# A change to a kernel

A Trainium2 kernel in Tile. Each change is traced through the code before it is run; then its result is given, and at the end why.

## The inputs

From the reference program:

~~~python
D_MODEL = 1024
BATCH = 1
SEQ = 2048
DEPTH = 1
ATTN_HEADS = 4
ATTN_HEAD_DIM = 64
ATTN_V_DIM = 2 * ATTN_HEAD_DIM
ATTN_WIDTH = ATTN_HEADS * ATTN_V_DIM
QK_COLS = ATTN_HEADS * 2 * ATTN_HEAD_DIM
Q_BLOCK = 128
CONV_CHANNELS = D_MODEL // 2
CONV_WIDTH = 31
N_BRANCHES = 2
IN_COLS = 2 * QK_COLS + ATTN_WIDTH + 2 * CONV_CHANNELS + N_BRANCHES * D_MODEL
N_GROUPS = 4
EXPERTS_PER_GROUP = 8
N_EXPERTS = N_GROUPS * EXPERTS_PER_GROUP
EXPERT_FF = D_MODEL // 2
TOP_K = 2
MOE_BLOCK = 128
PLE_DIM = 256
EPS = 1e-6
kernel_name = "hybrid_diffattn_conformer_hmoe_block"
~~~

The reference program's inputs, by name, type and shape:

~~~text
x: float32 [1, 2048, 1024]
p: float32 [1, 1, 2048, 256]
norm_mix: float32 [1, 1024]
w_in: float32 [1, 1024, 4608]
b_conv_in: float32 [1, 1024]
b_gate: float32 [1, 2048]
q_norm: float32 [1, 2, 64]
k_norm: float32 [1, 2, 64]
lambda_q1: float32 [1, 64]
lambda_k1: float32 [1, 64]
lambda_q2: float32 [1, 64]
lambda_k2: float32 [1, 64]
subln: float32 [1, 128]
w_attn_out: float32 [1, 512, 1024]
conv_w: float32 [1, 31, 512]
conv_b: float32 [1, 512]
conv_ln_g: float32 [1, 512]
conv_ln_b: float32 [1, 512]
w_conv_out: float32 [1, 512, 1024]
b_conv_out: float32 [1, 1024]
w_o: float32 [1, 1024, 1024]
norm_ffn: float32 [1, 1024]
w_router_group: float32 [1, 1024, 4]
b_router_group: float32 [1, 4]
w_router_expert: float32 [1, 1024, 32]
b_router_expert: float32 [1, 32]
w1: float32 [1, 32, 1024, 512]
w3: float32 [1, 32, 1024, 512]
w2: float32 [1, 32, 512, 1024]
norm_ple: float32 [1, 1024]
w_ple_gate: float32 [1, 1024, 1024]
b_ple_gate: float32 [1, 1024]
w_ple_proj: float32 [1, 256, 1024]
~~~

## The kernel

This version passes the check below. Parts that the changes do not touch are left out, as marked.

~~~python
import math
from contextlib import ExitStack
import numpy as np
import concourse.bass as bass
import concourse.tile as tile
from concourse import mybir
F32 = mybir.dt.float32
F32R = mybir.dt.float32r
BF16 = mybir.dt.bfloat16
I32 = mybir.dt.int32
AF = mybir.ActivationFunctionType
ALU = mybir.AluOpType
AX = mybir.AxisListType
PSUM = bass.MemoryType.PSUM
DRAM = bass.MemoryType.DRAM
P = 128
S = 2048
D = 1024
NT = S // P
NK = D // P
H = 4
HD = 64
C = 512
CW = 31
EPS = 1e-6
LAM_INIT = 0.8 - 0.6 * math.exp(0.0)
NE = 32
NG = 4
EPG = 8
FF = 512
HALF = 1024
HT = HALF // P
NSTAT = 2 * NE
NBLK = NSTAT + 48
PADS = 64
PV = {}
# ... lines 37 to 43 left out
NPV = _o
def f32(ap):
    return ap.bitcast(F32)
class K:
    def __init__(self, tc, A, out, stop=None):
        self.tc, self.nc, self.A, self.out = tc, tc.nc, A, out
        self.stop = stop
    def split(self, hi, lo, x, lo_eng=None):
        nc = self.nc
        nc.scalar.activation(hi, x, AF.Copy)
        (lo_eng or nc.vector).tensor_tensor(lo, x, f32(hi), ALU.subtract)
    def mm3(self, ps, lh, ll, rh, rl, start, stop):
        nc = self.nc
        nc.tensor.matmul(ps, lh, rh, start=start, stop=False)
        nc.tensor.matmul(ps, lh, rl, start=False, stop=False)
        nc.tensor.matmul(ps, ll, rh, start=False, stop=stop)
    def pv(self, name, j=0, n=1):
        a = PV[name][0] + j
        return self.pvt[:, a : a + n]
    def build(self):
        tc, nc = self.tc, self.nc
        with ExitStack() as ctx:
            cp = ctx.enter_context(tc.tile_pool(name="const", bufs=1))
            self.dr = ctx.enter_context(tc.tile_pool(name="scratch", bufs=1, space=DRAM))
            self.consts(cp)
            dr = self.dr
            self.QH = dr.tile([H, P, S], F32R, name="QH")
            self.QL = dr.tile([H, P, S], F32R, name="QL")
            self.KH = dr.tile([H, P, S], F32R, name="KH")
            self.KL = dr.tile([H, P, S], F32R, name="KL")
            self.V = dr.tile([H, P, NT, 2, P], F32R, name="V")
            self.G = dr.tile([16, P, S], F32, name="G")
            self.AT = dr.tile([4, P, S], F32, name="AT")
            self.HD = dr.tile([S, D], F32, name="HD")
            self.T = dr.tile([S + PADS, D], F32, name="T")
            self.Y = dr.tile([2 * (S + PADS), D], F32, name="Y")
            self.ctx = ctx
            self.CT = dr.tile([4, P, S], F32, name="CT")
            for st in ("mix", "keep", "attn", "merge", "route", "moe", "ple"):
                getattr(self, st)()
                if self.stop == st:
                    break
    def keep(self):
        cp = self.ctx.enter_context(self.tc.tile_pool(name="keep", bufs=1))
        self.L = cp.tile([P, NT, NG + NE], F32, name="L")
        self.wt = cp.tile([P, NT, 2], F32, name="wt")
        self.dst = cp.tile([P, NBLK], I32, name="dst")
        self.idx = cp.tile([P, NBLK], I32, name="idx")
        self.cnt = cp.tile([1, NE], I32, name="cnt")
        self.nov = cp.tile([1, NE], I32, name="nov")
        self.ovb = cp.tile([1, NE], I32, name="ovb")
    def consts(self, cp):
        nc, A = self.nc, self.A
        self.pvt = cp.tile([P, NPV], F32, name="pvt")
        nc.sync.dma_start(self.pvt, A["pv"])
        self.bc = cp.tile([P, 36 + 4 * HD], F32, name="bc")
        nc.sync.dma_start(self.bc, A["bc"])
        self.tokm = cp.tile([P, 2 * NT + 1], F32, name="tokm")
        nc.sync.dma_start(self.tokm, A["tokm"])
        cst = cp.tile([P, 4, P], F32, name="cst")
        nc.sync.dma_start(cst, A["cst"])
        self.ident = cst[:, 0, :]
        self.maskb = cp.tile([P, P], BF16, name="maskb")
        nc.vector.tensor_copy(self.maskb, cst[:, 1, :])
        self.identb = cp.tile([P, P], BF16, name="identb")
        nc.vector.tensor_copy(self.identb, cst[:, 0, :])
        self.trib = cp.tile([P, P], BF16, name="trib")
        nc.vector.tensor_copy(self.trib, cst[:, 2, :])
        self.iota = cst[:, 3, :]
        self.onesb = cp.tile([P, P], BF16, name="onesb")
        nc.vector.memset(self.onesb, 1.0)
        self.ones1 = cp.tile([P, 1], F32, name="ones1")
        nc.vector.memset(self.ones1, 1.0)
        self.eps = cp.tile([P, 1], F32, name="eps")
        nc.vector.memset(self.eps, EPS)
        self.qg8 = cp.tile([P, 1], F32, name="qg8")
        nc.vector.tensor_scalar_mul(self.qg8, self.pv("qg"), 1.0 / math.sqrt(HD))
        self.zero = cp.tile([P, P], F32, name="zero")
        nc.vector.memset(self.zero, 0.0)
    def rstd(self, pool, ss, shape, n, tag, bufs=None):
        nc = self.nc
        std = pool.tile(shape, F32, name=tag + "_std", tag=tag + "_std", bufs=bufs)
        nc.scalar.activation(std, ss, AF.Sqrt, bias=self.eps, scale=1.0 / n)
        nc.vector.reciprocal(std, std)
        return std
    def mix(self):
        tc, nc, A = self.tc, self.nc, self.A
        with ExitStack() as ctx:
            up = ctx.enter_context(tc.tile_pool(name="u", bufs=1))
            wp = ctx.enter_context(tc.tile_pool(name="w", bufs=4))
            sp = ctx.enter_context(tc.tile_pool(name="sp", bufs=2))
            cvp = ctx.enter_context(tc.tile_pool(name="cv", bufs=1))
            pp = ctx.enter_context(tc.tile_pool(name="pp", bufs=4, space=PSUM))
            px = ctx.enter_context(tc.tile_pool(name="px", bufs=4, space=PSUM))
            self.up, self.sp, self.pp, self.px, self.cvp = up, sp, pp, px, cvp
            self.avg512 = cvp.tile([P, P], F32, name="avg512")
            nc.vector.memset(self.avg512, 1.0 / C)
            self.halo = cvp.tile([P, 4, CW - 1], F32, name="halo")
            def weights(src, cols):
                hs, ls = [], []
                for q in range(2):
                    raw = wp.tile([P, 4, 384], F32, name="wraw", tag="wraw", bufs=2)[:, :, :cols]
                    nc.sync.dma_start(raw, src[q])
                    wh = wp.tile([P, 4, 384], F32R, name="wh", tag="wh")[:, :, :cols]
                    wl = wp.tile([P, 4, 384], F32R, name="wl", tag="wl")[:, :, :cols]
                    self.split(wh, wl, raw)
                    hs += [wh[:, i, :] for i in range(4)]
                    ls += [wl[:, i, :] for i in range(4)]
                return hs, ls
            steps = []
            for hf in range(2):
                steps += [("conv", hf, j) for j in range(4)] + [("head", hf, h) for h in range(H)]
                steps += [("gate", hf, j) for j in range(8)]
            def fetch(st):
                kind, _, j = st
                if kind == "head":
                    return weights(A["wqkv"][j], 384)
                return weights(A["wcg"][j + (4 if kind == "gate" else 0)], 256)
            u, stats, w, self.taps = None, None, None, []
            for i, st in enumerate(steps):
                kind, hf, j = st
                t0 = hf * HALF
                if kind == "conv" and j == 0:
                    u = self.mix_u(t0)
                    co = cvp.tile([P, 4, HALF], F32, name="co", tag="co")
                if w is None:
                    w = fetch(st)
                nw = fetch(steps[i + 1]) if i + 1 < len(steps) else None
                getattr(self, "mix_" + kind)(j, t0, w, u, *([co] if kind == "conv" else []))
                w = nw
                if kind == "gate" and j == 6:
                    self.pump(1000)
                    self.mix_ln(co, t0)
    def pump(self, n):
        for f in self.taps[:n]:
            f()
        self.taps = self.taps[n:]
    def mix_u(self, t0):
        nc, A, sp, px = self.nc, self.A, self.sp, self.px
        uh = [self.up.tile([P, HALF], F32R, name=f"uh{k}", tag=f"uh{k}") for k in range(NK)]
        ul = [self.up.tile([P, HALF], F32R, name=f"ul{k}", tag=f"ul{k}") for k in range(NK)]
        for n in range(2):
            ss = sp.tile([P, 4], F32, name="ss", tag="ss")
            a = t0 + n * 512
            for t in range(4):
                xt = sp.tile([P, D], F32, name="xt", tag="xt")
                nc.sync.dma_start(xt, A["x"][a + t * P : a + (t + 1) * P, :])
                nc.scalar.activation(xt, xt, AF.Square, accum_out=ss[:, t : t + 1])
            r = self.rstd(sp, ss, [P, 4], D, "u")
            R = px.tile([P, 512], F32, name="R", tag="px")
# ... lines 194 to 198 left out
            for k in range(NK):
                xT = sp.tile([P, 512], F32, name="xT", tag="xT")
                nc.sync.dma_start(xT, A["xT"][k * P : (k + 1) * P, a : a + 512])
                nc.vector.scalar_tensor_tensor(xT, xT, self.pv("g_mix", k), R, ALU.mult, ALU.mult)
                self.split(uh[k][:, s], ul[k][:, s], xT, nc.gpsimd if k % 3 == 2 else nc.vector)
        return uh, ul
    def channel_major(self, w, u, c, n):
        ps = self.pp.tile([P, 512], F32, name="ps", tag="ps")
        cs, ns = slice(c * P, (c + 1) * P), slice(n * 512, (n + 1) * 512)
        for k in range(NK):
            self.mm3(ps, w[0][k][:, cs], w[1][k][:, cs], u[0][k][:, ns], u[1][k][:, ns], k == 0, k == NK - 1)
        return ps
    def mix_conv(self, j, t0, w, u, co):
        nc, sp = self.nc, self.sp
        cb = sp.tile([P, CW - 1 + HALF], F32, name="cb", tag="cb", bufs=3)
# ... lines 214 to 217 left out
        for n in range(2):
            pg = self.channel_major(w, u, 1, n)
            pa = self.channel_major(w, u, 0, n)
            sg = sp.tile([P, 512], F32, name="sg", tag="sg", bufs=3)
# ... lines 222 to 228 left out
        def tap(i):
            wi = self.pvt[:, cw + i : cw + i + 1]
            if i == 0:
                nc.vector.tensor_scalar(acc, cb[:, 0:HALF], wi, self.pv("conv_b", j), ALU.mult, ALU.add)
            else:
                nc.vector.scalar_tensor_tensor(acc, cb[:, i : i + HALF], wi, acc, ALU.mult, ALU.add)
        self.taps += [lambda i=i: tap(i) for i in range(CW)]
        self.pump(8)
    def mix_gate(self, j, t0, w, u):
        nc, sp = self.nc, self.sp
        for c in range(2):
            for n in range(2):
                ps = self.channel_major(w, u, c, n)
                sg = sp.tile([P, 512], F32, name="sg", tag="sg", bufs=3)
                nc.scalar.activation(sg, ps, AF.Sigmoid, bias=self.pv("b_gate", 2 * j + c))
                nc.scalar.dma_start(self.G[2 * j + c, :, t0 + n * 512 : t0 + (n + 1) * 512], sg)
                self.pump(2)
    def mix_head(self, h, t0, w, u):
        nc, sp, px = self.nc, self.sp, self.px
        (wh, wl), (uh, ul) = w, u
        for g in range(2):
            qk = sp.tile([P, 4, 256], F32, name="qk", tag="qk")
            ss = sp.tile([P, 4, 4], F32, name="qkss", tag="qkss")
            vt = sp.tile([P, 4, 2, P], F32R, name="vt", tag="vt")
            for i in range(4):
                ps = self.pp.tile([P, 512], F32, name="ps", tag="ps")[:, :384]
# ... lines 255 to 258 left out
                sq = sp.tile([P, 256], F32, name="sq", tag="sq")
# ... lines 260 to 267 left out
            tq = px.tile([P, 512], F32, name="tq", tag="px")
            tk = px.tile([P, 512], F32, name="tk", tag="px")
            for i in range(4):
                qn = sp.tile([P, 256], F32, name="qn", tag="qn")
# ... lines 272 to 280 left out
            for ps, gain, DH, DL in ((tq, self.qg8, self.QH, self.QL), (tk, self.pv("kg"), self.KH, self.KL)):
                hi = sp.tile([P, 512], F32R, name="qhi", tag="qhi")
                lo = sp.tile([P, 512], F32R, name="qlo", tag="qlo")
# ... lines 284 to 287 left out
    def mix_ln(self, co, t0):
        nc, sp, px = self.nc, self.sp, self.px
        for n in range(2):
            s = slice(n * 512, (n + 1) * 512)
            pm = px.tile([P, 512], F32, name="pm", tag="px")
            for j in range(4):
                nc.tensor.matmul(pm, self.avg512, co[:, j, s], start=j == 0, stop=j == 3)
            pvar = px.tile([P, 512], F32, name="pvar", tag="px")
            for j in range(4):
                nc.vector.tensor_tensor(co[:, j, s], co[:, j, s], pm, ALU.subtract)
                sq = sp.tile([P, 512], F32, name="lnsq", tag="sg", bufs=3)
# ... lines 299 to 301 left out
            for j in range(4):
                y = sp.tile([P, 512], F32, name="lny", tag="sg", bufs=3)
# ... lines 304 to 306 left out
    def attn(self):
        tc, nc = self.tc, self.nc
        with ExitStack() as ctx:
            kp = ctx.enter_context(tc.tile_pool(name="kv", bufs=2))
            ap = ctx.enter_context(tc.tile_pool(name="ap", bufs=4))
            sp = ctx.enter_context(tc.tile_pool(name="asp", bufs=2))
            pS = ctx.enter_context(tc.tile_pool(name="pS", bufs=2, space=PSUM))
            pT = ctx.enter_context(tc.tile_pool(name="pT", bufs=2, space=PSUM))
            pO = ctx.enter_context(tc.tile_pool(name="pO", bufs=1, space=PSUM))
            self.ap_, self.asp, self.pS, self.pT, self.pO = ap, sp, pS, pT, pO
            neglam = sp.tile([P, 1], F32, name="neglam", bufs=1)
            pr = sp.tile([P, 2, HD], F32, name="lampr", bufs=1)
            lam2 = sp.tile([P, 2], F32, name="lam2", bufs=1)
# ... lines 320 to 326 left out
            sub8 = sp.tile([P, 1], F32, name="sub8", bufs=1)
            nc.vector.tensor_scalar_mul(sub8, self.pv("subln"), 1.0 - LAM_INIT)
            todo = None
            for h in range(H):
                Kt = kp.tile([P, 2, S], F32R, name="Kt", tag="K")
                Vt = kp.tile([P, NT, 2, P], F32R, name="Vt", tag="V")
# ... lines 333 to 337 left out
                O = sp.tile([P, S], F32, name="O", tag="O")
                pst = pO.tile([P, NT], F32, name="pst", tag="st")
                for hf in range(2):
                    Qt = kp.tile([P, 4, HALF], F32R, name="Qt", tag="Q")
# ... lines 342 to 353 left out
    def attn_norm(self, h, O, pst, sub8):
        nc = self.nc
        r = self.rstd(self.asp, pst, [P, NT], P, "sub")
        for g in range(4):
            R = self.pT.tile([P, 512], F32, name="aR", tag="tp")
# ... lines 359 to 366 left out
    def attn_probs(self, g, q0, Qt, Kt):
        nc, sp = self.nc, self.asp
        nch = (2 * g + 4) // 4
        nm = sp.tile([P, 2, 2, 4], F32, name="nm", tag="nm")
        sums = sp.tile([P, 2, 2, 4], F32, name="sums", tag="sums")
        ps_ = []
        for qi in range(2):
            i = 2 * g + qi
            pr = self.ap_.tile([P, 2, S], F32, name="pr", tag="pr")
            ps_.append(pr)
            for c in range(nch):
                w = min(4, i + 1 - 4 * c) * P
                n = max(w, 256)
                sc = self.pS.tile([P, 2, 512], F32, name="sc", tag="sc")
# ... lines 381 to 394 left out
        s = sp.tile([P, 2, 2, 4], F32, name="s", tag="s")
        tot = sp.tile([P, 2, 2], F32, name="tot", tag="tot")
        if nch > 1:
            f = sp.tile([P, 2, 2, 4], F32, name="f", tag="f")
# ... lines 399 to 421 left out
    def attn_out(self, g, ps_, Vt, O, pst):
        nc, sp = self.nc, self.asp
        po = self.pO.tile([P, 256], F32, name="po", tag="po")
        for b in range(g + 1):
            tp = self.pT.tile([P, 2, 256], F32, name="tp", tag="tp")
# ... lines 427 to 431 left out
            ah = sp.tile([P, 2, 256], F32R, name="ah", tag="ah", bufs=3)
            al = sp.tile([P, 2, 256], F32R, name="al", tag="al", bufs=3)
# ... lines 434 to 438 left out
        sq = sp.tile([P, 256], F32, name="asq", tag="asq")
# ... lines 440 to 442 left out
    def merge(self):
        tc, nc, A = self.tc, self.nc, self.A
        with ExitStack() as ctx:
            wp = ctx.enter_context(tc.tile_pool(name="mw", bufs=3))
            mp = ctx.enter_context(tc.tile_pool(name="mm", bufs=1))
            sp = ctx.enter_context(tc.tile_pool(name="msp", bufs=2))
            pp = ctx.enter_context(tc.tile_pool(name="mpp", bufs=4, space=PSUM))
            px = ctx.enter_context(tc.tile_pool(name="mpx", bufs=2, space=PSUM))
            pr = ctx.enter_context(tc.tile_pool(name="mpr", bufs=1, space=PSUM))
            gffn = mp.tile([P, D], F32, name="gffn")
            nc.sync.dma_start(gffn, A["g_ffn"])
            wr = mp.tile([P, NK, 36], F32, name="wr")
# ... lines 455 to 458 left out
            def fetch(i):
                q, s = steps[i]
                raw = wp.tile([P, 2048], F32, name="mraw", tag="mraw", bufs=2)
                nc.sync.dma_start(raw, A["wac"][s] if s < 4 else A["wo"][s - 4])
                wh = wp.tile([P, 2048], F32R, name="mwh", tag="mwh")
                wl = wp.tile([P, 2048], F32R, name="mwl", tag="mwl")
                self.split(wh, wl, raw)
                return wh, wl
            def branch(src, q, tag):
                hi = mp.tile([P, 4, 512], F32R, name=tag + "h", tag=tag + "h")
                lo = mp.tile([P, 4, 512], F32R, name=tag + "l", tag=tag + "l")
                for j in range(4):
                    raw = sp.tile([P, 512], F32, name="braw", tag="braw", bufs=3)
                    nc.sync.dma_start(raw, src[j, :, q * 512 : (q + 1) * 512])
                    self.split(hi[:, j, :], lo[:, j, :], raw)
                return hi, lo
            w = fetch(0)
            bq = [branch(self.AT, 0, "ba"), branch(self.CT, 0, "bc")]
            for i, (q, st) in enumerate(steps):
                cur = w
                if i + 1 < len(steps):
                    w = fetch(i + 1)
                if st == 0:
                    br = bq
                    mh = mp.tile([P, NK, 512], F32R, name="mh", tag="mh")
                    ml = mp.tile([P, NK, 512], F32R, name="ml", tag="ml")
                    hq = mp.tile([P, 4, D], F32, name="hq", tag="hq", bufs=2)
# ... lines 486 to 488 left out
                if st < 4:
                    wh, wl = (x.rearrange("p (j m k c) -> p j m k c", j=2, m=2, k=4) for x in cur)
                    for jj in range(2):
                        j = st * 2 + jj
                        ga = sp.tile([P, 2, 512], F32, name="ga", tag="ga")
# ... lines 494 to 496 left out
                        for m in range(2):
                            ps = pp.tile([P, 512], F32, name="mps", tag="mps")
# ... lines 499 to 504 left out
                        nc.vector.scalar_tensor_tensor(ga[:, 1, :], y[1], self.pv("b_co", j), ga[:, 1, :], ALU.add, ALU.mult)
                        nc.gpsimd.tensor_tensor(ga[:, 0, :], ga[:, 0, :], ga[:, 1, :], ALU.add)
                        self.split(mh[:, j, :], ml[:, j, :], ga[:, 0, :])
                    if st == 3 and q < 3:
                        bq = [branch(self.AT, q + 1, "ba"), branch(self.CT, q + 1, "bc")]
                else:
                    cc = st - 4
                    wh, wl = (x.rearrange("p (k c) -> p k c", k=NK) for x in cur)
                    for t in range(4):
                        ps = pp.tile([P, 512], F32, name="mps", tag="mps")[:, :256]
# ... lines 515 to 521 left out
    def merge_tail(self, q, hq, gffn, wr, sp, px, pr):
        nc = self.nc
        ss = sp.tile([P, 4], F32, name="hss", tag="hss")
        for t in range(4):
            a = q * 512 + t * P
            junk = sp.tile([P, D], F32, name="tt", tag="tt")
# ... lines 528 to 530 left out
        for t in range(4):
            a = q * 512 + t * P
            tt = sp.tile([P, D], F32, name="tt", tag="tt")
            nc.vector.scalar_tensor_tensor(tt, hq[:, t, :], r[:, t : t + 1], gffn, ALU.mult, ALU.mult)
            nc.scalar.dma_start(self.T[a : a + P, :], tt)
            tT = sp.tile([P, NK, P], F32, name="tT", tag="tT")
            for g in range(2):
                ps = px.tile([P, 512], F32, name="tps", tag="tps")
# ... lines 539 to 541 left out
            lp = pr.tile([P, 36], F32, name="lp", tag="lp")
            for k in range(NK):
                nc.tensor.matmul(lp, tT[:, k, :], wr[:, k, :], start=k == 0, stop=k == NK - 1)
            nc.vector.tensor_tensor(self.L[:, q * 4 + t, :], lp, self.bc[:, :36], ALU.add)
    def route(self):
        tc, nc = self.tc, self.nc
        V = nc.vector
        with ExitStack() as ctx:
            rp = ctx.enter_context(tc.tile_pool(name="rt", bufs=1))
            pp = ctx.enter_context(tc.tile_pool(name="rps", bufs=1, space=PSUM))
            n = 0
            def new(*shape, dt=F32):
                nonlocal n
                n += 1
                return rp.tile([P, *shape], dt, name=f"r{n}")
            def bc(ap, shape, axis):
                return ap.unsqueeze(axis).to_broadcast([P, *shape])
            def first(vals, top, k):
                eq, c, o = new(NT, k), new(NT, k), new(NT, k)
                V.tensor_tensor(eq, vals, bc(top, (NT, k), 2), ALU.is_equal)
                io = bc(self.iota[:, :k], (NT, k), 1)
                V.tensor_scalar(c, eq, -64.0, 64.0, ALU.mult, ALU.add)
                V.tensor_tensor(c, c, io, ALU.add)
                i = new(NT)
                V.tensor_reduce(i, c, AX.X, ALU.min)
                V.tensor_tensor(o, io, bc(i, (NT, k), 2), ALU.is_equal)
                return o
            L = self.L
            gl, el = L[:, :, :NG], L[:, :, NG:].rearrange("p t (g e) -> p t g e", g=NG)
            gmax, gsum = new(NT), new(NT)
            V.tensor_reduce(gmax, gl, AX.X, ALU.max)
            ge = new(NT, NG)
            V.tensor_tensor(ge, gl, bc(gmax, (NT, NG), 2), ALU.subtract)
            nc.scalar.activation(ge, ge, AF.Exp)
            V.tensor_reduce(gsum, ge, AX.X, ALU.add)
            og = first(gl, gmax, NG)
            gate = new(NT)
            gp = new(NT, NG)
            V.reciprocal(gsum, gsum)
            V.tensor_tensor(gp, ge, bc(gsum, (NT, NG), 2), ALU.mult)
            V.tensor_tensor(gp, gp, og, ALU.mult)
            V.tensor_reduce(gate, gp, AX.X, ALU.add)
            es = new(NT, NG, EPG)
            V.tensor_tensor(es, el, bc(og, (NT, NG, EPG), 3), ALU.mult)
            ev = new(NT, EPG)
            V.tensor_reduce(ev, es.rearrange("p t g e -> p t e g"), AX.X, ALU.add)
            emax, esum = new(NT), new(NT)
            V.tensor_reduce(emax, ev, AX.X, ALU.max)
            V.tensor_tensor(ev, ev, bc(emax, (NT, EPG), 2), ALU.subtract)
            nc.scalar.activation(ev, ev, AF.Exp)
            V.tensor_reduce(esum, ev, AX.X, ALU.add)
            V.reciprocal(esum, esum)
            V.tensor_tensor(ev, ev, bc(esum, (NT, EPG), 2), ALU.mult)
            p1, p2, ps = new(NT), new(NT), new(NT)
            V.tensor_reduce(p1, ev, AX.X, ALU.max)
            o1 = first(ev, p1, EPG)
            ev2 = new(NT, EPG)
            V.scalar_tensor_tensor(ev2, o1, -2.0, ev, ALU.mult, ALU.add)
            V.tensor_reduce(p2, ev2, AX.X, ALU.max)
            o2 = first(ev2, p2, EPG)
            V.tensor_tensor(ps, p1, p2, ALU.add)
# ... lines 603 to 606 left out
            E = []
            for o in (o1, o2):
                e = new(NT, NG, EPG)
                V.tensor_tensor(e, bc(og, (NT, NG, EPG), 3), bc(o, (NT, NG, EPG), 2), ALU.mult)
                E.append(e.rearrange("p t g e -> p t (g e)"))
            Sb = new(NT, NE, dt=BF16)
            V.tensor_tensor(Sb, E[0], E[1], ALU.add)
            pre = pp.tile([P, NT, NE], F32, name="pre")
            tot = pp.tile([P, NT, NE], F32, name="tot")
            nc.tensor.matmul(pre, self.trib, Sb, start=True, stop=True)
            nc.tensor.matmul(tot, self.onesb, Sb, start=True, stop=True)
            base = new(NT + 1, NE)
            V.memset(base[:, 0, :], 0.0)
            for t in range(NT):
                V.tensor_tensor(base[:, t + 1, :], base[:, t, :], tot[:, t, :], ALU.add)
            pos = new(NT, NE)
            V.tensor_tensor(pos, base[:, :NT, :], pre, ALU.add)
            cnt = base[:, NT, :]
            V.tensor_copy(self.cnt, cnt[:1, :])
            nbi, nb = new(NE, dt=I32), new(NE)
            V.tensor_scalar_add(nb, cnt, float(P - 1))
            V.tensor_copy(nbi, nb)
            V.tensor_single_scalar(nbi, nbi, 7, ALU.arith_shift_right)
            V.tensor_copy(self.nov, nbi[:1, :])
            V.tensor_copy(nb, nbi)
            V.tensor_scalar(nb, nb, -2.0, 0.0, ALU.add, ALU.max)
            a, b = new(NE), new(NE)
            V.memset(a[:, :1], 0.0)
            V.tensor_copy(a[:, 1:], nb[:, : NE - 1])
            d = 1
            while d < NE:
                V.tensor_copy(b[:, :d], a[:, :d])
                V.tensor_tensor(b[:, d:], a[:, d:], a[:, : NE - d], ALU.add)
                a, b = b, a
                d *= 2
            V.tensor_copy(self.ovb, a[:1, :])
            pk, ek, ok = new(NT, 2), new(NT, 2), new(NT, 2)
            for k in range(2):
                for dst, src in ((pk, pos), (ek, bc(self.iota[:, :NE], (NT, NE), 1)), (ok, bc(a, (NT, NE), 1))):
                    tmp = new(NT, NE)
                    V.tensor_tensor(tmp, E[k], src, ALU.mult)
                    V.tensor_reduce(dst[:, :, k], tmp, AX.X, ALU.add)
            pi, bi, mi = new(NT, 2, dt=I32), new(NT, 2, dt=I32), new(NT, 2, dt=I32)
            V.tensor_copy(pi, pk)
            V.tensor_single_scalar(bi, pi, 7, ALU.arith_shift_right)
            V.tensor_single_scalar(mi, pi, 127, ALU.bitwise_and)
            bf, mf, blk, i2 = new(NT, 2), new(NT, 2), new(NT, 2), new(NT, 2)
            V.tensor_copy(bf, bi)
            V.tensor_copy(mf, mi)
            V.tensor_single_scalar(i2, bf, 2.0, ALU.is_ge)
            V.scalar_tensor_tensor(blk, ek, 2.0, bf, ALU.mult, ALU.add)
            V.scalar_tensor_tensor(ok, ek, -2.0, ok, ALU.mult, ALU.add)
            V.tensor_scalar_add(ok, ok, float(NSTAT - 2))
            V.tensor_tensor(ok, ok, i2, ALU.mult)
            V.tensor_tensor(blk, blk, ok, ALU.add)
            pi_ = pp.tile([P, NBLK], F32, name="pidx")
            for t in range(NT):
                for k in range(2):
                    oh = rp.tile([P, P], F32, name="oh", tag="oh", bufs=4)
                    V.tensor_scalar(oh, self.iota, mf[:, t, k : k + 1], None, ALU.is_equal)
                    ob = rp.tile([P, NBLK], F32, name="ob", tag="ob", bufs=4)
                    V.tensor_scalar(ob, self.iota[:, :NBLK], blk[:, t, k : k + 1], self.tokm[:, 2 * t + k : 2 * t + k + 1], ALU.is_equal, ALU.mult)
                    i = 2 * t + k
                    nc.tensor.matmul(pi_, oh, ob, start=i == 0, stop=i == 2 * NT - 1)
            free = new(NBLK)
            V.tensor_scalar(free, pi_, 0.0, self.tokm[:, 2 * NT :], ALU.is_ge, ALU.mult)
            V.scalar_tensor_tensor(self.dst, pi_, 2.0 * S, free, ALU.add, ALU.add)
            V.tensor_single_scalar(self.idx, self.dst, 1, ALU.arith_shift_right)
    def moe(self):
        tc, nc, A = self.tc, self.nc, self.A
        ET = mybir.EngineType
        ctx = self.ctx
        self.wp = ctx.enter_context(tc.tile_pool(name="ew", bufs=8))
        self.ep = ctx.enter_context(tc.tile_pool(name="ep", bufs=2))
        self.eu = ctx.enter_context(tc.tile_pool(name="eu", bufs=4, space=PSUM))
        self.et = ctx.enter_context(tc.tile_pool(name="et", bufs=2, space=PSUM))
        self.ed = ctx.enter_context(tc.tile_pool(name="ed", bufs=2, space=PSUM))
        engines = [ET.PE, ET.Activation, ET.DVE, ET.Pool, ET.SP]
        col = lambda t, b: t[:, b : b + 1]
        w = [self.chunk(A["w13"][0, c]) for c in range(4)] + [self.chunk(A["w2"][0, c]) for c in range(2)]
        xs0, xs1 = self.gather(col(self.idx, 0)), self.gather(col(self.idx, 1))
        xt = self.turned(xs0)
        xs0 = self.gather(col(self.idx, 2))
        for e in range(NE):
            nw = []
            if e + 1 < NE:
                nw = [self.chunk(A["w13"][e + 1, c]) for c in range(2)]
            def early():
                nonlocal xs1, xt1
                xt1 = self.turned(xs1)
                if e + 1 < NE:
                    xs1 = self.gather(col(self.idx, 2 * e + 3))
            def late():
                nonlocal xs0, xt
                if e + 1 < NE:
                    xt = self.turned(xs0)
                if e + 2 < NE:
                    xs0 = self.gather(col(self.idx, 2 * e + 4))
            xt1 = None
            self.block(w, xt, col(self.dst, 2 * e), early, late)
            n = nc.values_load(self.cnt[0:1, e : e + 1], engines=engines, min_val=0, max_val=S)
            with tc.If(n > P):
                self.block(w, xt1, col(self.dst, 2 * e + 1))
                with tc.If(n > 2 * P):
                    nb = nc.values_load(self.nov[0:1, e : e + 1], engines=engines, min_val=0, max_val=NT)
                    ob = nc.values_load(self.ovb[0:1, e : e + 1], engines=engines, min_val=0, max_val=32)
                    with tc.For_i(2, nb, 1) as i:
                        b = ob + i + (NSTAT - 2)
                        ix = self.ep.tile([P, 1], I32, name="ix", tag="ix")
                        nc.gpsimd.tensor_copy(ix, self.idx[:, bass.ds(b, 1)])
                        dx = self.ep.tile([P, 1], I32, name="dx", tag="dx")
                        nc.gpsimd.tensor_copy(dx, self.dst[:, bass.ds(b, 1)])
                        self.block(w, self.turned(self.gather(ix, "y"), xt1), dx)
            if e + 1 < NE:
                nw += [self.chunk(A["w13"][e + 1, c]) for c in range(2, 4)] + [self.chunk(A["w2"][e + 1, c]) for c in range(2)]
            w = nw
    def chunk(self, src, lo_eng=None):
        nc = self.nc
        raw = self.wp.tile([P, 2048], F32, name="eraw", tag="eraw", bufs=2)
        nc.sync.dma_start(raw, src)
        wh = self.wp.tile([P, 2048], F32R, name="ewh", tag="ewh")
        wl = self.wp.tile([P, 2048], F32R, name="ewl", tag="ewl")
        for i in range(2):
            c = slice(i * 1024, (i + 1) * 1024)
            self.split(wh[:, c], wl[:, c], raw[:, c], lo_eng)
        return wh, wl
    def gather(self, idx, tag="xs"):
        xs = self.ep.tile([P, D], F32, name="xs", tag=tag, bufs=3)
        self.nc.gpsimd.indirect_dma_start(
            out=xs, out_offset=None, in_=self.T[:, :], in_offset=bass.IndirectOffsetOnAxis(ap=idx, axis=0)
        )
        return xs
    def turned(self, x, into=None):
        nc = self.nc
        if into is None:
            into = tuple(self.ep.tile([P, NK, P], F32R, name=n, tag=n) for n in ("xh", "xl"))
        xh, xl = into
        for g in range(2):
            ps = self.et.tile([P, 512], F32, name="tps", tag="et")
            for k in range(4):
                c = g * 4 + k
                nc.tensor.transpose(ps[:, k * P : (k + 1) * P], x[:, c * P : (c + 1) * P], self.ident)
            s = slice(g * 4, g * 4 + 4)
            self.split(xh[:, s, :], xl[:, s, :], ps.rearrange("p (k c) -> p k c", k=4))
        return xh, xl
    def block(self, w, xt, dst, early=lambda: None, late=lambda: None):
        nc, ep = self.nc, self.ep
        xh, xl = xt
        def up(f, m):
            wh, wl = (x.rearrange("p (k c) -> p k c", k=NK) for x in w[2 * f + m])
            ps = self.eu.tile([P, 256], F32, name="ups", tag="eu")
            for k in range(NK):
                self.mm3(ps, xh[:, k, :], xl[:, k, :], wh[:, k, :], wl[:, k, :], k == 0, k == NK - 1)
            return ps
        def gated(u, v):
            hd = ep.tile([P, 256], F32, name="hd", tag="hd")
            nc.scalar.activation(hd, u, AF.Silu)
            nc.vector.tensor_tensor(hd, hd, v, ALU.mult)
            return hd
        def turn(hd):
            ps = self.et.tile([P, 512], F32, name="hps", tag="et")[:, :256]
            for k in range(2):
                nc.tensor.transpose(ps[:, k * P : (k + 1) * P], hd[:, k * P : (k + 1) * P], self.ident)
            hh = ep.tile([P, 256], F32R, name="hh", tag="hh")
            hl = ep.tile([P, 256], F32R, name="hl", tag="hl")
            self.split(hh, hl, ps)
            return hh, hl
        def down(f, n, ht):
            wh, wl = (x.rearrange("p (k c) -> p k c", k=2) for x in w[4 + f])
            for k in range(2):
                ks, ns = slice(k * P, (k + 1) * P), slice(n * 512, (n + 1) * 512)
                self.mm3(yd[n], ht[0][:, ks], ht[1][:, ks], wh[:, k, ns], wl[:, k, ns], f == 0 and k == 0, f == 1 and k == 1)
        h0 = gated(up(0, 0), up(0, 1))
        early()
        u = up(1, 0)
        t0 = turn(h0)
        h1 = gated(u, up(1, 1))
        yd = [self.ed.tile([P, 512], F32, name="yd", tag="ed") for _ in range(2)]
        down(0, 0, t0)
        t1 = turn(h1)
        down(0, 1, t0)
        late()
        down(1, 0, t1)
        down(1, 1, t1)
        y = ep.tile([P, D], F32, name="y", tag="y", bufs=3)
        nc.scalar.copy(y[:, :512], yd[0])
        nc.scalar.copy(y[:, 512:], yd[1])
        nc.gpsimd.indirect_dma_start(
            out=self.Y[:, :], out_offset=bass.IndirectOffsetOnAxis(ap=dst, axis=0), in_=y, in_offset=None
        )
    def ple(self):
        nc, A, ep = self.nc, self.A, self.ep
        wg = [self.chunk(A["wpg"][c]) for c in range(4)]
        wq, wql = (x.rearrange("p (k c) -> p k c", k=2) for x in self.chunk(A["wpp"]))
        gb = self.wp.tile([P, 2, D], F32, name="gb", tag="eraw", bufs=2)
        nc.sync.dma_start(gb, A["gbple"])
        for t in range(NT):
            a = t * P
            h2 = ep.tile([P, D], F32, name="h2", tag="h2")
            nc.sync.dma_start(h2, self.HD[a : a + P, :])
            for k in range(2):
                ys = ep.tile([P, D], F32, name="ys", tag="xs", bufs=3)
                nc.sync.dma_start(ys, self.Y[:, :].rearrange("(s k) d -> s k d", k=2)[a : a + P, k, :])
                nc.vector.scalar_tensor_tensor(h2, ys, self.wt[:, t, k : k + 1], h2, ALU.mult, ALU.add)
            hn = ep.tile([P, D], F32, name="hn", tag="y", bufs=3)
            ss = ep.tile([P, 1], F32, name="pss", tag="pss")
            nc.scalar.activation(hn, h2, AF.Square, accum_out=ss)
            r = self.rstd(ep, ss, [P, 1], D, "p")
            nc.vector.scalar_tensor_tensor(hn, h2, r, gb[:, 0, :], ALU.mult, ALU.mult)
            xh, xl = self.turned(hn)
            pt = ep.tile([P, 2, P], F32, name="pt", tag="hd")
            nc.sync.dma_start(pt, A["pT"][t])
            ph = ep.tile([P, 2, P], F32R, name="ph", tag="hh")
            pl = ep.tile([P, 2, P], F32R, name="pl", tag="hl")
            self.split(ph, pl, pt)
            pd = []
            for n in range(2):
                ps = self.ed.tile([P, 512], F32, name="pd", tag="ed")
# ... lines 825 to 828 left out
            sg = ep.tile([P, D], F32, name="psg", tag="y", bufs=3)
            for c in range(4):
                wh, wl = (x.rearrange("p (k c) -> p k c", k=NK) for x in wg[c])
                ps = self.eu.tile([P, 256], F32, name="gps", tag="eu")
# ... lines 833 to 837 left out
            for n in range(2):
                ns = slice(n * 512, (n + 1) * 512)
                nc.vector.tensor_tensor(sg[:, ns], sg[:, ns], pd[n], ALU.mult)
            nc.gpsimd.tensor_tensor(sg, sg, h2, ALU.add)
            nc.scalar.dma_start(self.out[a : a + P, :], sg)
def layout(inputs):
# ... lines 844 to 847 left out
    def cols(*parts):
        return np.concatenate([w[..., i : i + n] for i, n in parts], -1).transpose(0, 2, 1, 3)
    def pc(v):
        return v.reshape(-1, P).T
    pv = np.concatenate([
        pc(a["norm_mix"]), pc(a["b_conv_in"]), pc(a["b_gate"]), pc(a["q_norm"].reshape(-1)), pc(a["k_norm"].reshape(-1)),
# ... lines 854 to 857 left out
    cst = np.stack([
        np.eye(P), np.where(i[None, :] <= i[:, None], 0.0, -1e30), i[:, None] < i[None, :], np.broadcast_to(i, (P, P)),
    ], 1).astype(np.float32)
    def bcast(*vs):
        v = np.concatenate(vs)
        return np.broadcast_to(v, (P, v.size))
    we, wc = a["w_attn_out"].reshape(4, P, 4, 2, P), a["w_conv_out"].reshape(4, P, 4, 2, P)
    w13 = np.stack([a["w1"], a["w3"]], 1).reshape(NE, 2, NK, P, 2, 256)
    out = {
        "tokm": np.concatenate([
            (np.arange(2 * S, dtype=np.float32) - 2 * S).reshape(NT, P, 2).transpose(1, 0, 2).reshape(P, -1), i[:, None],
        ], 1),
        "wac": np.stack([we, wc]).transpose(3, 2, 4, 0, 1, 5).reshape(4, P, 2048),
        "wo": a["w_o"].reshape(NK, P, 4, 256).transpose(2, 1, 0, 3).reshape(4, P, 2048),
        "g_ffn": bcast(a["norm_ffn"]),
        "wr": np.concatenate([a["w_router_group"], a["w_router_expert"]], 1).reshape(NK, P, 36).transpose(1, 0, 2),
        "w13": w13.transpose(0, 4, 1, 3, 2, 5).reshape(NE, 4, P, 2048),
        "w2": a["w2"].reshape(NE, 2, 2, P, D).transpose(0, 1, 3, 2, 4).reshape(NE, 2, P, 2048),
        "wpg": a["w_ple_gate"].reshape(NK, P, 4, 256).transpose(2, 1, 0, 3).reshape(4, P, 2048),
        "wpp": a["w_ple_proj"].reshape(2, P, D).transpose(1, 0, 2).reshape(P, 2048),
        "gbple": np.stack([bcast(a["norm_ple"]), bcast(a["b_ple_gate"])], 1),
        "pT": a["p"][0].reshape(NT, P, 2, P).transpose(0, 3, 2, 1),
        "bc": bcast(a["b_router_group"], a["b_router_expert"], a["lambda_q1"], a["lambda_k1"], a["lambda_q2"], a["lambda_k2"]),
        "x": x, "xT": f(x.T), "pv": f(pv), "cst": f(cst),
        "wqkv": np.stack([cols((h * P, P), (512 + h * P, P), (1024 + h * P, P)) for h in range(H)]),
        "wcg": np.stack([cols((1536 + j * P, P), (2048 + j * P, P)) for j in range(4)]
                        + [cols((2560 + j * 256, 256)) for j in range(8)]),
    }
    return {k: f(v) for k, v in out.items()}
def body(tc, A, out, stop=None):
    k = K(tc, A, out, stop)
    k.build()
    return k
def kernel(**inputs):
    import concourse.bacc as bacc
    from concourse.bass_utils import run_bass_kernel_spmd
    nc = bacc.Bacc("TRN2", target_bir_lowering=False, num_devices=1)
    arrays = {f"in_{k}": v for k, v in layout(inputs).items()}
    A = {k[3:]: nc.dram_tensor(k, v.shape, mybir.dt.from_np(v.dtype), kind="ExternalInput").ap() for k, v in arrays.items()}
    out = nc.dram_tensor("out", (S, D), F32, kind="ExternalOutput").ap()
    with tile.TileContext(nc) as tc:
        body(tc, A, out)
    r = run_bass_kernel_spmd(nc, [arrays], core_ids=[0])
    return r.results[0]["out"].reshape(1, S, D)
~~~

## The check

Each version is built for the chip and then run in the instruction-level simulator with its race detector on. The run must end, and the outputs must be finite and agree with the reference within bounds. A version can fail by a data race, a semaphore race, a deadlock, NaN or inf, wrong values, a read of memory that it has not written, or a refusal by the build. The simulator fills memory that was never written with NaN and refuses most reads of bytes that still belong to an earlier tile. Tile gives a tile its slot at its first write; tiles of one tag take their slots in the order in which the code first writes them, while other ready work may be reordered; a deadlock over slots is found when the kernel is built. The race detector takes semaphore waits and drains, with what follows from them, as order. Queue order serves between TensorE's matmuls and transposes, except in the row-tile case below; on another engine it does not order a compute instruction's write after an earlier compute instruction's read, whatever the distance. It also counts as data races, when nothing orders them, two engines on one PSUM bank and 32-partition quadrant, reads included; two matmuls from different row tiles of one tiling mode into one bank and quadrant; and two Pool instructions in which different Q7 cores both read or both write the same 16 partitions, the cores being counted from each operand's start partition. A wait on an engine's compute instruction covers its earlier compute instructions. Most reads of SBUF or PSUM bytes last written under another tensor's name are refused, padding included.

## Change 1, to the kernel above

~~~diff
--- before.py
+++ after.py
@@ -90,6 +90,7 @@
         self.dst = cp.tile([P, NBLK], I32, name="dst")
         self.idx = cp.tile([P, NBLK], I32, name="idx")
         self.cnt = cp.tile([1, NE], I32, name="cnt")
+        self.eid = cp.tile([1, NE], I32, name="eid")
         self.nov = cp.tile([1, NE], I32, name="nov")
         self.ovb = cp.tile([1, NE], I32, name="ovb")
     def consts(self, cp):
@@ -622,14 +623,21 @@
             pos = new(NT, NE)
             V.tensor_tensor(pos, base[:, :NT, :], pre, ALU.add)
             cnt = base[:, NT, :]
-            V.tensor_copy(self.cnt, cnt[:1, :])
-            nbi, nb = new(NE, dt=I32), new(NE)
+            key, rank, slot, hi16 = new(NE), new(NE), new(NE), new(NE)
+            V.scalar_tensor_tensor(key, cnt, -float(NE), self.iota[:, :NE], ALU.mult, ALU.add)
+            V.memset(key[:, :1], -1e6)
+            less = new(NE, NE)
+            V.tensor_tensor(less, bc(key, (NE, NE), 1), bc(key, (NE, NE), 2), ALU.is_lt)
+            V.tensor_reduce(rank, less, AX.X, ALU.add)
+            V.tensor_scalar(slot, rank, -4.0, 2.0 * NE - 1, ALU.mult, ALU.add)
+            V.scalar_tensor_tensor(slot, rank, NE / 2.0, slot, ALU.is_ge, ALU.mult)
+            V.scalar_tensor_tensor(slot, rank, 2.0, slot, ALU.mult, ALU.add)
+            nbi, nb, nbf = new(NE, dt=I32), new(NE), new(NE)
             V.tensor_scalar_add(nb, cnt, float(P - 1))
             V.tensor_copy(nbi, nb)
             V.tensor_single_scalar(nbi, nbi, 7, ALU.arith_shift_right)
-            V.tensor_copy(self.nov, nbi[:1, :])
-            V.tensor_copy(nb, nbi)
-            V.tensor_scalar(nb, nb, -2.0, 0.0, ALU.add, ALU.max)
+            V.tensor_copy(nbf, nbi)
+            V.tensor_scalar(nb, nbf, -2.0, 0.0, ALU.add, ALU.max)
             a, b = new(NE), new(NE)
             V.memset(a[:, :1], 0.0)
             V.tensor_copy(a[:, 1:], nb[:, : NE - 1])
@@ -639,10 +647,9 @@
                 V.tensor_tensor(b[:, d:], a[:, d:], a[:, : NE - d], ALU.add)
                 a, b = b, a
                 d *= 2
-            V.tensor_copy(self.ovb, a[:1, :])
             pk, ek, ok = new(NT, 2), new(NT, 2), new(NT, 2)
             for k in range(2):
-                for dst, src in ((pk, pos), (ek, bc(self.iota[:, :NE], (NT, NE), 1)), (ok, bc(a, (NT, NE), 1))):
+                for dst, src in ((pk, pos), (ek, bc(slot, (NT, NE), 1)), (ok, bc(a, (NT, NE), 1))):
                     tmp = new(NT, NE)
                     V.tensor_tensor(tmp, E[k], src, ALU.mult)
                     V.tensor_reduce(dst[:, :, k], tmp, AX.X, ALU.add)
@@ -659,6 +666,13 @@
             V.tensor_scalar_add(ok, ok, float(NSTAT - 2))
             V.tensor_tensor(ok, ok, i2, ALU.mult)
             V.tensor_tensor(blk, blk, ok, ALU.add)
+            own, pick = new(NE, NE), new(NE, NE)
+            V.tensor_tensor(own[:1], bc(slot, (NE, NE), 1)[:1], bc(self.iota[:, :NE], (NE, NE), 2)[:1], ALU.is_equal)
+            for dst, src in ((self.eid, self.iota[:, :NE]), (self.cnt, cnt), (self.nov, nbf), (self.ovb, a)):
+                nc.gpsimd.tensor_tensor(pick[:1], own[:1], bc(src, (NE, NE), 1)[:1], ALU.mult)
+                red = new(NE)
+                V.tensor_reduce(red[:1], pick[:1], AX.X, ALU.add)
+                V.tensor_copy(dst, red[:1])
             pi_ = pp.tile([P, NBLK], F32, name="pidx")
             for t in range(NT):
                 for k in range(2):
@@ -687,39 +701,48 @@
         xs0, xs1 = self.gather(col(self.idx, 0)), self.gather(col(self.idx, 1))
         xt = self.turned(xs0)
         xs0 = self.gather(col(self.idx, 2))
-        for e in range(NE):
-            nw = []
-            if e + 1 < NE:
-                nw = [self.chunk(A["w13"][e + 1, c]) for c in range(2)]
-            def early():
-                nonlocal xs1, xt1
-                xt1 = self.turned(xs1)
-                if e + 1 < NE:
-                    xs1 = self.gather(col(self.idx, 2 * e + 3))
-            def late():
-                nonlocal xs0, xt
-                if e + 1 < NE:
-                    xt = self.turned(xs0)
-                if e + 2 < NE:
-                    xs0 = self.gather(col(self.idx, 2 * e + 4))
-            xt1 = None
-            self.block(w, xt, col(self.dst, 2 * e), early, late)
-            n = nc.values_load(self.cnt[0:1, e : e + 1], engines=engines, min_val=0, max_val=S)
-            with tc.If(n > P):
-                self.block(w, xt1, col(self.dst, 2 * e + 1))
-                with tc.If(n > 2 * P):
-                    nb = nc.values_load(self.nov[0:1, e : e + 1], engines=engines, min_val=0, max_val=NT)
-                    ob = nc.values_load(self.ovb[0:1, e : e + 1], engines=engines, min_val=0, max_val=32)
-                    with tc.For_i(2, nb, 1) as i:
-                        b = ob + i + (NSTAT - 2)
-                        ix = self.ep.tile([P, 1], I32, name="ix", tag="ix")
-                        nc.gpsimd.tensor_copy(ix, self.idx[:, bass.ds(b, 1)])
-                        dx = self.ep.tile([P, 1], I32, name="dx", tag="dx")
-                        nc.gpsimd.tensor_copy(dx, self.dst[:, bass.ds(b, 1)])
-                        self.block(w, self.turned(self.gather(ix, "y"), xt1), dx)
-            if e + 1 < NE:
-                nw += [self.chunk(A["w13"][e + 1, c]) for c in range(2, 4)] + [self.chunk(A["w2"][e + 1, c]) for c in range(2)]
-            w = nw
+        val = lambda t, e, lo, hi, eng=engines: nc.values_load(t[0:1, e : e + 1], engines=eng, min_val=lo, max_val=hi)
+        with tc.manual_schedule(engines={ET.SP}):
+            for e in range(NE):
+                nw, more = [], e + 1 < NE
+                if more:
+                    ne = val(self.eid, e + 1, 0, NE - 1, [ET.SP])
+                    src = [A["w13"][bass.ds(ne, 1), c] for c in range(4)] + [A["w2"][bass.ds(ne, 1), c] for c in range(2)]
+                    nw = [self.chunk(src[c]) for c in range(2)]
+                def early():
+                    nonlocal xs1, xt1
+                    xt1 = self.turned(xs1)
+                    if more:
+                        xs1 = self.gather(col(self.idx, 2 * e + 3))
+                def late():
+                    nonlocal xs0, xt
+                    if more:
+                        xt = self.turned(xs0)
+                    if e + 2 < NE:
+                        xs0 = self.gather(col(self.idx, 2 * e + 4))
+                xt1 = None
+                self.block(w, xt, col(self.dst, 2 * e), early, late)
+                n = val(self.cnt, e, 0, S)
+                with tc.If(n > P):
+                    g = self.ep.tile([P, D], F32, name="g", tag="y", bufs=3)
+                    ob = val(self.ovb, e, 0, 32, [ET.Pool])
+                    with tc.If(n > 2 * P):
+                        self.gather(self.column(self.idx, ob + NSTAT, "ix"), g)
+                    self.block(w, xt1, col(self.dst, 2 * e + 1))
+                    with tc.If(n > 2 * P):
+                        self.block(w, self.turned(g, xt1), self.column(self.dst, ob + NSTAT, "dx"), y=g)
+                        with tc.If(n > 3 * P):
+                            with tc.For_i(3, val(self.nov, e, 0, NT), 1) as i:
+                                b = ob + i + (NSTAT - 2)
+                                self.gather(self.column(self.idx, b, "ix"), g)
+                                self.block(w, self.turned(g, xt1), self.column(self.dst, b, "dx"), y=g)
+                if more:
+                    nw += [self.chunk(s_) for s_ in src[2:]]
+                w = nw
+    def column(self, t, b, tag):
+        c = self.ep.tile([P, 1], I32, name=tag, tag=tag)
+        self.nc.gpsimd.tensor_copy(c, t[:, bass.ds(b, 1)])
+        return c
     def chunk(self, src, lo_eng=None):
         nc = self.nc
         raw = self.wp.tile([P, 2048], F32, name="eraw", tag="eraw", bufs=2)
@@ -730,8 +753,9 @@
             c = slice(i * 1024, (i + 1) * 1024)
             self.split(wh[:, c], wl[:, c], raw[:, c], lo_eng)
         return wh, wl
-    def gather(self, idx, tag="xs"):
-        xs = self.ep.tile([P, D], F32, name="xs", tag=tag, bufs=3)
+    def gather(self, idx, xs=None):
+        if xs is None:
+            xs = self.ep.tile([P, D], F32, name="xs", tag="xs", bufs=3)
         self.nc.gpsimd.indirect_dma_start(
             out=xs, out_offset=None, in_=self.T[:, :], in_offset=bass.IndirectOffsetOnAxis(ap=idx, axis=0)
         )
@@ -749,7 +773,7 @@
             s = slice(g * 4, g * 4 + 4)
             self.split(xh[:, s, :], xl[:, s, :], ps.rearrange("p (k c) -> p k c", k=4))
         return xh, xl
-    def block(self, w, xt, dst, early=lambda: None, late=lambda: None):
+    def block(self, w, xt, dst, early=lambda: None, late=lambda: None, y=None):
         nc, ep = self.nc, self.ep
         xh, xl = xt
         def up(f, m):
@@ -788,7 +812,8 @@
         late()
         down(1, 0, t1)
         down(1, 1, t1)
-        y = ep.tile([P, D], F32, name="y", tag="y", bufs=3)
+        if y is None:
+            y = ep.tile([P, D], F32, name="y", tag="y", bufs=3)
         nc.scalar.copy(y[:, :512], yd[0])
         nc.scalar.copy(y[:, 512:], yd[1])
         nc.gpsimd.indirect_dma_start(
~~~

### Trace

**1. The diff, in order.**
- `keep`: new tile `eid` [1,32] I32, 128 bytes per partition.
- `route`, ranking: `key`, `rank`, `slot`, `less` [P,32,32], `nbf`; the old direct copies into `cnt`, `nov`, `ovb` go. `hi16` is made and never used.
- `route`, positions: `ek` sums `slot` instead of the expert number.
- `route`, tables: `own`, `pick`, `red`; Pool products, Vector sums, copies into `eid`, `cnt`, `nov`, `ovb`.
- `moe`: weight addresses from a register `ne`, SP under `manual_schedule`, a tile `g` of tag `y`, the third block taken out of the loop, which now starts at 3.
- `column`, `gather`, `block`: an index helper, an optional destination, an optional `y`.

**2. Is the rank a permutation?** `key = -32*cnt + iota`. Two experts with equal counts differ by their index, and different counts differ by at least 32 against an index spread of 31, so keys are distinct. Counts up to 2048 give 65536, exact in fp32. `key[:, :1]` becomes -1e6, below every other key. `less[i,j]` is `key[j] < key[i]`: axis 1 of `bc` repeats over i, axis 2 over j. The sum over j gives ranks 0..31, with expert 0 at rank 0.

**3. Does `slot` hit every place once?** The first line gives `63 - 4*rank`; the second zeroes it for rank below 16; the third adds `2*rank`. Rank 0 gives 0, rank 1 gives 2, rank 15 gives 30. Rank 16 gives 63-64+32 = 31, rank 17 gives 29, rank 31 gives 1. Even places then odd places: a permutation. Expert 0 sits in place 0, which matches the static first load `A["w13"][0, c]`.

**4. Do block numbers still agree?** For the first two blocks, `blk = 2*slot + bf`. For later blocks `ok = a - 2*slot + 62`, giving `a + bf + 62`; the slot cancels. With `bf`=2 that is `a+64`, with `bf`=3 it is `a+65`. The consumer uses `ob + NSTAT` = `ob+64` for the third block and `ob + i + 62` at i=3, `ob+65`. They match. With `ob` at most 32 and i at most 15 the largest bound is 109, under `NBLK` = 112.

**5. Are the tables right and written before use?** `own[i,j]` is `slot[j] == i`. Multiplying by `src[j]` and summing over j picks the owner of place i. After doublings 1, 2, 4, 8, 16 the name `a` holds the final prefix sum; nothing rebinds it before the table loop. `nbf` is not overwritten, since `nb` takes the `max`. `cnt` is still `base[:, NT, :]`. Only partition 0 of `own`, `pick`, `red` is written, and only partition 0 is read. Each `dst` is wholly written [1,32], with an exact integer converted to I32.

**6. Engine rules there.** Pool reads only SBUF: `own`, `iota`, `base`, `nbf`, `a`; none is PSUM. Vector inputs all start at partition 0, so the two-quadrant condition cannot arise. `pick` is rewritten four times by Pool after Vector reads; these are tracked tile accesses, so a semaphore is made for each write after read. All four Pool products start at partition 0 on the same core, so the different-core case does not occur.

**7. Space.** In route, 12 KiB is added while the big pools are closed. In moe the pool is near full, so it is added up: `eraw` 16384, `ewh` and `ewl` 131072; `xs` 12288, `xh` and `xl` 16384, `y` 12288, `hd`/`hh`/`hl` 6144, `h2` 8192, small tiles about 200: 202952. Visible constants besides `pvt` are about 5000, and `keep` is 3712 plus 128. That is about 211800, before `pvt`. Against about 212,800 that leaves about 1,000 for `pvt`; its column count is partly left out, the visible uses pointing to some 180 columns, 720 bytes. The Trainium skill's SBUF page gives about 208 KiB usable. It appears to fit, with only 128 bytes new. `g` uses the existing tag `y` at the same 4096 bytes.

**8. Weights for the next place.** At e=0, `ne = eid[1]`, chunks 0 and 1 take `ewh` slots 7 and 8; the other four follow the If, when place 0's six are released. At e=15 the same ring turns over. At e=31 `more` is false and nothing is fetched. SP held in written order meets chunks 0–1, the `cnt` load and If, then chunks 2–5: each raw slot depends only on earlier splits, and those on earlier blocks. No cycle over `eraw` (2) or `ewh` (8).

**9. Is the dynamic source legal?** `A["w13"][bass.ds(ne, 1), c]` keeps a leading size-1 dimension: [1,128,2048] into `raw` [128,2048]. Element count and order agree, and the slowest dimension that is not 1 is 128 on both sides. Whether the builder insists on equal rank is not shown; the Trainium skill does not say. This stays a residual risk, as does the unseen body of `manual_schedule`.

**10. `g` across conditionals.** First write: the gather under the first `n > 2*P`. Readers: `turned(g, xt1)` under the second, with the same `n`, so g is never read when unwritten. Tag `y` order: y(e), g, the second block's y; three slots. y(e) is freed by its scatter, g by its last block. At most g and one other are held while a third is wanted: no deadlock.

**11. Reuse of `g` as output.** In the third block, PE transposes read `g`, then `nc.scalar.copy(y[:, :512], yd[0])` writes it, fed by matmuls after those transposes; then the scatter reads it. The loop's first gather writes `g` after that scatter; is this ordered? The Trainium skill on DMA says two DMAs through one engine are not ordered, completion semaphore apart. `g` is a tracked tile, so the wait is generated; in later trips the back edge drains. `n > 3*P` implies `nov` at least 4, so the loop runs from 3 with at least one trip.

**12. `xt1` and registers.** `turned(g, xt1)` overwrites after the second block's matmuls read it, tracked. `ob` is loaded on Pool only and used only by `column`, which is a Pool copy. `ne` is loaded on SP only and used only by `sync` DMAs. `ix` and `dx` have two slots and each is consumed by one DMA.

**13. Weighing.** No fault follows from a printed line. The riskiest new access is the loop's gather into `g` after the scatter from `g`, closed by both naming the same tile in `self.gather(..., g)` and `y=g`. What remains open is the builder's handling of the leading size-1 dimension and of SP's fixed order. The forecast is a pass.

Verdict before the run: it passes the check (chance of passing: 75 in 100).

### Result

The version passed the check.

## Why change 1 passed

A near version was refused by the build:

~~~text
AssertionError: tensor_tensor on nc.gpsimd: is_equal with in0 dt.float32, in1 dt.float32 and out dt.float32 has no Pool-engine datapath: with a floating-point out the Pool engine runs only pow, or add, subtract and mult on floating-point inputs (neuron-cc: NCC_IBIR766 "the Pool engine only supports pow/add/subtract/mult for float TensorTensor", or NCC_IXCG966 / NCC_IXCG083 when in0 is a 32- or 64-bit integer); use nc.vector.tensor_tensor
  line 923, in kernel: body(tc, A, out)
  line 913, in body: k.build()
  line 83, in build: getattr(self, st)()
  line 670, in route: nc.gpsimd.tensor_tensor(own[:1], bc(slot, (NE, NE), 1)[:1], bc(self.iota[:, :NE], (NE, NE), 2)[:1], ALU.is_equal)
~~~

From that version to this one (the hunks that bear on the fault; one other is left out):

~~~diff
--- before.py
+++ after.py
@@ -668,5 +668,5 @@
             V.tensor_tensor(blk, blk, ok, ALU.add)
             own, pick = new(NE, NE), new(NE, NE)
-            nc.gpsimd.tensor_tensor(own[:1], bc(slot, (NE, NE), 1)[:1], bc(self.iota[:, :NE], (NE, NE), 2)[:1], ALU.is_equal)
+            V.tensor_tensor(own[:1], bc(slot, (NE, NE), 1)[:1], bc(self.iota[:, :NE], (NE, NE), 2)[:1], ALU.is_equal)
             for dst, src in ((self.eid, self.iota[:, :NE]), (self.cnt, cnt), (self.nov, nbf), (self.ovb, a)):
                 nc.gpsimd.tensor_tensor(pick[:1], own[:1], bc(src, (NE, NE), 1)[:1], ALU.mult)
~~~

The easiest place to break is the operation chosen for the new one-hot table. `own` is built with `ALU.is_equal` on float32 inputs into a float32 output, beside four products that do run on `nc.gpsimd`.

The near version issued that comparison as `nc.gpsimd.tensor_tensor(own[:1], ...)`, and the build stopped there: is_equal with these dtypes "has no Pool-engine datapath". The deciding rule comes from the message: with a floating-point out, Pool runs only pow, or add, subtract and mult on floating-point inputs.

The passing line is `V.tensor_tensor(own[:1], ..., ALU.is_equal)`. The products left on Pool, `nc.gpsimd.tensor_tensor(pick[:1], own[:1], ..., ALU.mult)`, use a permitted operation, with float32 operands throughout.

The permutation of `slot`, the matching `ob + NSTAT`, and the reuse of one tile through `self.gather(..., g)` and `y=g` keep the remaining data flow consistent. The near version's refusal came in `route`, so it shows nothing about its `moe` code, and the hunk left out is not printed.

On a chip. No chip run of this version is shown, and a pass in the simulator leaves that open.

The trace in hindsight. The pass was forecast from sound reasons for the data flow, but the risk that the near version exposed was not tested. Step 6 checked "Pool reads only SBUF", start partitions and cores; it never asked whether Pool can run `ALU.mult` on these dtypes, nor why `is_equal` stands on Vector. Its "rewritten four times by Pool after Vector reads" miscounts: Pool writes `pick` four times, and only the last three of those writes follow a Vector read.

Step 7 is false in "12 KiB is added": `less`, `own` and `pick` take 12288 bytes, and nine [P,32] tiles (`key`, `rank`, `slot`, `hi16`, `nbf`, four `red`) take 1152, giving 13440. The moe sum recounts to 202952.

Step 7 rested on an estimated `pvt`. Step 9 left open the size-1 dimension and `manual_schedule`; the pass settles both for this build, and the space doubt too.

To carry over. When a change puts a new `tensor_tensor` on Pool, check its operation against its input and output dtypes, as well as memory and partitions: by the message, a float-output `is_equal` is refused there while a float `mult` is allowed.
